# A change to a kernel

A Trainium2 kernel in raw Bass. Each change is traced through the code before it is run; then its result is given, and at the end why.

## The inputs

From the reference program:

~~~python
D_MODEL = 2048
BATCH = 1
SEQ = 512
DEPTH = 1
D_SSD = D_MODEL // 2
D_ATT = D_MODEL // 4
D_SC = D_MODEL // 4
D_MIX = D_SSD + D_ATT + D_SC
SSD_HEAD_DIM = 64
SSD_HEADS = D_SSD // SSD_HEAD_DIM
SSD_GROUPS = 2
SSD_HEADS_PER_GROUP = SSD_HEADS // SSD_GROUPS
SSD_STATE = 128
SSD_CONV = 4
SSD_CHUNK = 128
SSD_CONV_DIM = D_SSD + 2 * SSD_GROUPS * SSD_STATE
ATT_HEAD_DIM = 64
ATT_HEADS = D_ATT // ATT_HEAD_DIM
IDX_HEADS = 8
IDX_DIM = 64
TOPK_MAX = 256
Q_BLOCK = 128
REL_BUCKETS = 32
REL_MAX_DIST = 128
SC_GROUPS = 8
SC_CONV = 3
D_FF = 5632
FFN_CONV = 3
NORM_EPS = 1e-6
IN_SIZES = (D_SSD, SSD_CONV_DIM, SSD_HEADS,
            D_ATT, D_ATT, D_ATT,
            IDX_HEADS * IDX_DIM, IDX_DIM, IDX_HEADS,
            D_SC, D_SC, D_SC)
D_IN_PROJ = (D_SSD + SSD_CONV_DIM + SSD_HEADS + 3 * D_ATT
             + IDX_HEADS * IDX_DIM + IDX_DIM + IDX_HEADS + 3 * D_SC)
kernel_name = "hybrid_ssd_dsa_shortconv_block"
~~~

The reference program's inputs, by name, type and shape:

~~~text
x: float32 [1, 512, 2048]
norm_mix: float32 [1, 2048]
w_in: float32 [1, 2048, 6232]
ssd_conv_w: float32 [1, 4, 1536]
ssd_conv_b: float32 [1, 1536]
ssd_dt_bias: float32 [1, 16]
ssd_a_log: float32 [1, 16]
ssd_d: float32 [1, 16]
ssd_norm: float32 [1, 1024]
att_q_norm: float32 [1, 64]
att_k_norm: float32 [1, 64]
rel_bias: float32 [32, 8]
sc_conv_w: float32 [1, 3, 512]
w_out: float32 [1, 2048, 2048]
norm_ffn: float32 [1, 2048]
ffn_w_gate: float32 [1, 2048, 5632]
ffn_w_up: float32 [1, 2048, 5632]
ffn_conv_w: float32 [1, 3, 5632]
ffn_w_down: float32 [1, 5632, 2048]
~~~

## The kernel

This version passes the check below. Parts that the changes do not touch are left out, as marked.

~~~python
from contextlib import ExitStack
import numpy as np
import concourse.bass as bass
from concourse import mybir
P = 128
T = 512
D = 2048
KT = D // P
NCH = T // P
D_FF = 5632
FT = D_FF // P
FP = FT // 2
HT = T // 2
FK = KT // 2
KAPPA = [4, 5, 4, 5, 4]
PAIRS = [[0, 1, 2, 20], [3, 4, 5, 21, 6], [7, 8, 9, 10], [11, 12, 13, 14, 15], [16, 17, 18, 19]]
NCHUNK = len(KAPPA)
NPAIR = KT // 2
NUNIT = FT + NPAIR * NCHUNK
KMAX = max(KAPPA)
HEADS = 8
SSD_HEADS = 16
TOPK = 128
BUCKETS = 32
D_SSD, D_ATT, D_SC = 1024, 512, 512
OFF_Z = 0
OFF_XS = OFF_Z + D_SSD
OFF_B = OFF_XS + D_SSD
OFF_C = OFF_B + 256
OFF_DT = OFF_C + 256
OFF_Q = OFF_DT + SSD_HEADS
OFF_K = OFF_Q + D_ATT
OFF_V = OFF_K + D_ATT
OFF_QI = OFF_V + D_ATT
OFF_KI = OFF_QI + 512
OFF_WI = OFF_KI + 64
OFF_SCB = OFF_WI + 8
OFF_SCC = OFF_SCB + D_SC
OFF_SCH = OFF_SCC + D_SC
M_KI, M_DT, M_WI = 0, 64, 96
# ... lines 41 to 54 left out
TILES = proj_tiles()
NPROJ = len(TILES)
TILE_OF = {(kind, j): t for t, (kind, j, _) in enumerate(TILES)}
QN_OUT = 4 * NPROJ
TN_OUT = NPROJ
QN_END = QN_OUT + 4 * KT
NRAW, NW = 4, 8
A11, A12, A21, A22 = 0, 1, 2, 3
ACTS = [0, 1, 2, 6, 3, 5, 4]
B11, T1, T2, T3, T4, B22, B21 = 0, 1, 2, 3, 4, 5, 6
PC_NAMES = [("gmix", 16), ("gffn", 16), ("cw", 48), ("cb", 12), ("scw", 12), ("fcw", 132), ("dskip", 8),
            ("gssd", 8), ("gq", 1), ("gk", 1), ("dtb", 16), ("alog", 16), ("eps", 1)]
PC = {}
# ... lines 68 to 71 left out
NPC = _n
CM_NAMES = ["ident", "triu", "causal", "ones", "halves"]
NEG = -1.0e30
TAKEN = -3.0e38
EPS = 1e-6
IDX_AT = 4 * 5 + 2
TOPK_AT = IDX_AT + 4
ATT_AT = 4 * 17
SPLIT_AT = 4 * 46
XSUM_Q = 2
X_CUTS = [0, 1, 2, 4, 6, 8, 10, 12, 16]
SQ_AFTER = {7: 0, 9: 1, 11: 2, 13: 3, 15: 4}
SQ_LATE = {0: 5, 1: 6, 2: 7}
WARM = 3
N_IDX = 3 * HEADS
N_ROUND = 3 * (TOPK // 8)
N_ATT = HEADS * NCH
N_PAIR = N_ATT // 2
COPIES = 32
def att_unit(u):
    return 2 * (u // 8) + u % 2, (u % 8) // 2
# ... lines 93 to 96 left out
        kind, before, q = TILES[a // 4 - 1][0], TILES[a // 4 - 2][0], a % 4
# ... lines 98 to 112 left out
def hybrid_block(nc, xT, w_in, w_out, w_gu, w_dn, params, relb, cmats, onehot, bias_rows, acs_rows, x2_rows, act_hi, act_lo, out):
    F32, F32R = mybir.dt.float32, mybir.dt.float32r
    ALU = mybir.AluOpType
    ACT = mybir.ActivationFunctionType
    with ExitStack() as ctx:
        def sb(name, shape, dt=F32):
            return ctx.enter_context(nc.sbuf_tensor(name, shape, dt))
        def sem(name):
            return ctx.enter_context(nc.semaphore(name))
        KB = 1024
        def at(offset, name, shape, dt=F32):
            with ExitStack() as r:
                if offset:
                    r.enter_context(nc.sbuf_tensor(name + "_below", [P, offset // 4], F32))
                return r.enter_context(nc.sbuf_tensor(name, shape, dt))
        RING, SMALL = 96 * KB, 136 * KB
        WORK = SMALL + 5888
        EXTRA = WORK + 64 * KB
# ... lines 131 to 145 left out
        comb6 = at(EXTRA, "comb6", [P, 2, FK, HT], F32R)
        def yq(q, part):
            return WORK + (8 * (q % 4) + 32 * (q // 4) + 4 * part) * KB
        raw11 = at(RING, "raw11", [P, FK * P])
# ... lines 150 to 157 left out
        p16v = at(yq(3, 1) + KB, "p16v", [P, HT])
        p15v = at(yq(3, 1) + 2 * KB, "p15v", [P, HT])
        p12v = at(yq(3, 1) + 3 * KB, "p12v", [P, HT])
        gpad = at(yq(6, 1), "gpad", [P, T + 2])
        x2a = at(yq(7, 1), "x2a", [P, 2, T])
        upv = at(RING + 8 * KB, "upv", [P, T])
        act = [at(RING + 10 * KB + 8 * KB * i, f"act{i}", [P, 8, HT]) for i in range(2)]
        thi = at(RING + 26 * KB, "thi", [P, 7, HT], F32R)
        tlo = at(RING + 33 * KB, "tlo", [P, 7, HT], F32R)
        x2b = at(RING + 10 * KB, "x2b", [P, 8, T])
        x2c = at(yq(3, 1), "x2c", [P, 2, T])
        x2d = at(yq(6, 1), "x2d", [P, 2, T])
        tails = [yq(0, 0), yq(1, 0), yq(2, 0), yq(3, 0), yq(4, 0), yq(5, 0), yq(6, 0), yq(7, 0),
                 yq(0, 1), yq(2, 1), yq(4, 1), yq(1, 1), yq(5, 1), RING]
        fifth = [at(o + KMAX * P * 4, f"fifth{i}", [P, HT], F32R) for i, o in enumerate(tails)]
        ctx.enter_context(nc.sbuf_tensor("reserved", [P, (EXTRA + 16 * KB) // 4], F32))
        def C(name):
            return cm[:, CM_NAMES.index(name), :]
        def par(name, j=0, n=1):
            return pc[:, PC[name] + j:PC[name] + j + n]
        def wk(at, n):
            return work[:, at:at + n]
        qi = wk(0, 2048).rearrange("p (j t) -> p j t", j=4)
        relu = wk(2048, 1024).rearrange("p (j t) -> p j t", j=2)
        misc = wk(3072, 512)
        ki_hi = wk(3584, 512)
        vT = wk(3072, 1024).rearrange("p (j t) -> p j t", j=2)
        nsq = wk(4096, 1024).rearrange("p (j t) -> p j t", j=2)
# ... lines 186 to 194 left out
        small = 13952
# ... lines 196 to 233 left out
        ps = ctx.enter_context(nc.psum_tensor("ps", [P, 8, T], F32))
        def bank(i):
            return ps[:, i, :]
        def acc(t):
            return bank({2: 6, 3: 7}.get(t, t % 2))
# ... lines 239 to 271 left out
        loaded11, loaded12, loaded21 = sem("loaded11"), sem("loaded12"), sem("loaded21")
        loaded22 = [sem("loaded22_0"), sem("loaded22_1")]
        copied21 = sem("copied21")
        sum1_ready, sum2_ready, sum3_ready, sum4_ready = sem("sum1_ready"), sem("sum2_ready"), sem("sum3_ready"), sem("sum4_ready")
        f_hi, f_lo_pool, f_lo_dve, f_used = sem("f_hi"), sem("f_lo_pool"), sem("f_lo_dve"), sem("f_used")
        p1_copied, p1_full, x_read, z_read, y_read = sem("p1_copied"), sem("p1_full"), sem("x_read"), sem("z_read"), sem("y_read")
        p12_copied, mlp_step, up_part, up_early, tap0_done = sem("p12_copied"), sem("mlp_step"), sem("up_part"), sem("up_early"), sem("tap0_done")
        taps_done, f_silu, f_act = sem("taps_done"), sem("f_silu"), sem("f_act")
        t_sum, t_hi, t_lo, t_hi_stored, t_lo_stored = sem("t_sum"), sem("t_hi"), sem("t_lo"), sem("t_hi_stored"), sem("t_lo_stored")
        c_loaded = [sem(f"c_loaded{i}") for i in range(7)]
        x2_loaded = [sem(f"x2_loaded{i}") for i in range(NPAIR)]
        d_add = sem("d_add")
        out_stored = sem("out_stored")
        block = ctx.enter_context(nc.Block())
        class Chain:
            def __init__(self, eng, s):
                self.eng, self.s, self.n, self.base = eng, s, 0, 0
            def link(self, ins):
                self.n += 1
                ins.then_inc(self.s, 1)
                self.eng.wait_ge(self.s, self.base + self.n)
        def wait_tile(eng, t):
            eng.wait_ge(w_used, max(4 * (t + 1), 8))
        def wait_read(eng, t):
            eng.wait_ge(acc_read[t % 2], t // 2 + 1)
        def load_x(eng, i):
            a, b = X_CUTS[i], X_CUTS[i + 1]
            eng.dma_start(resid[:, a:b, :], xT[:, a:b, :]).then_inc(x_loaded[i], 16)
        def lin(u, a, b):
            return a * u + b if isinstance(u, int) else 4 * a * u[0] + (a * u[1] + b)
        def step(u, n):
            return u + n if isinstance(u, int) else (u[0], u[1] + n)
        def lane(u):
            return (u if isinstance(u, int) else u[1]) % 4
        def gate_up(u):
            return not isinstance(u, int) or u < FT
        def width(u):
            return P * (FK if gate_up(u) else KAPPA[(u - FT) // NPAIR])
        def slot(u, pos):
            return (3 * lane(u) + pos) % 4
        def twice(u):
            return u // 2 if isinstance(u, int) else 2 * u[0] + u[1] // 2
        def wide(first):
            return ps[:, first:first + 2, :].rearrange("p a t -> p (a t)")
        def stream(t):
            return bank(t)[:, 0:HT]
        def small(t):
            return bank(t)[:, HT:T]
        LEFT, RIGHT = 2, 4
        X, Z, Y, MLP = 6, 7, 1, 0
        late, early = slice(HT, T), slice(0, HT)
        def xbank(u):
            return stream(X if gate_up(u) or (u - FT) % 2 == 0 else MLP)
        HI, LO = 0, 1
        def block_of(b):
            return comb[:, b] if b < 6 else comb6
        def x2_tile(d):
            return (x2a[:, d, :] if d < 2 else x2b[:, d - 2, :] if d < 6 else x2c[:, d - 6, :] if d < 8 else x2b[:, d - 4, :] if d < 12
                    else x2d[:, d - 12, :] if d < 14 else upv[:, :] if d == 14 else sqsum[:, :])
        def pieces(c, b):
            half, pairs = 4 * (c % 2), PAIRS[c]
            run = [m for m in pairs[:4] if m < FP - 2]
            found = [(block_of(b)[:, part, half:half + len(run), :], store[b, :, run[0]:run[0] + len(run), :])
                     for part, store in ((HI, act_hi), (LO, act_lo))]
            if len(pairs) == 5:
                found += [(fifth[2 * b + part][:, :], store[b, :, pairs[4], :]) for part, store in ((HI, act_hi), (LO, act_lo))]
            return found
        def chunk_loads(c):
            return 16 * sum(len(pieces(i, 0)) for i in range(c + 1))
        def load_chunk(eng, c, pos):
            last = max(m for m in PAIRS[c] if m < FP - 2)
            eng.wait_ge(t_hi_stored, 16 * (last + 1))
            eng.wait_ge(t_lo_stored, 16 * (last + 1))
            for dst, src in pieces(c, ACTS[pos]):
                eng.dma_start(dst.bitcast(F32), src).then_inc(c_loaded[pos], 16)
        @block.sync
        def _(sp_):
            def load(slot, n, src, width):
                if not isinstance(n, int) or n >= NRAW:
                    sp_.wait_ge(lo_ready, n - NRAW + 1)
                sp_.dma_start(raw[:, slot % NRAW, 0:width], src).then_inc(raw_loaded[slot % NRAW], 16)
            for n in range(8):
                load(n, n, w_in[n % 2, :, n // 2 * T:(n // 2 + 1) * T], T)
# ... lines 355 to 359 left out
            for d in range(KT):
# ... lines 361 to 368 left out
                if d >= 3 and d + 1 < KT:
# ... lines 370 to 373 left out
                    sp_.dma_start(xring[:, i, :], xT[:, d + 1, :]).then_inc(xr_loaded[i], 16)
            def weights(u, block, dst, done):
                if gate_up(u):
                    src = w_gu[4 * u + block]
                else:
                    src = w_dn[4 * (u - FT) + block, :, 0:width(u)]
                sp_.dma_start(dst[:, 0:width(u)], src).then_inc(done, 16)
            def load_x2(p):
                if p == NPAIR - 1:
                    sp_.dma_start(upv[:, :], x2_rows[2 * p]).then_inc(x2_loaded[p], 16)
                    sp_.dma_start(sqsum[:, :], x2_rows[2 * p + 1]).then_inc(x2_loaded[p], 16)
                    return
                dst = {1: x2b[:, 0:2, :], 2: x2b[:, 2:4, :], 3: x2c[:, :, :], 4: x2b[:, 4:6, :], 5: x2b[:, 6:8, :], 6: x2d[:, :, :]}[p]
                sp_.dma_start(dst, x2_rows[2 * p:2 * p + 2].rearrange("d p t -> p d t")).then_inc(x2_loaded[p], 16)
            def unit(u):
                if u == 0:
# ... lines 390 to 433 left out
            for u in range(4, NUNIT):
                unit(u)
                c, pos = divmod(u - FT - 1 + NPAIR, NPAIR)
                if u > FT and c < NCHUNK and pos < 7:
                    sp_.wait_ge(f_used, 7 * (FT + NPAIR * (c - 1)))
                    load_chunk(sp_, c, pos)
        @block.gpsimd
        def _(pool):
            def low(slot, n, width):
                pool.wait_ge(hi_ready, n + 1)
                nc.gpsimd.tensor_tensor(wlo[:, slot % NW, 0:width], raw[:, slot % NRAW, 0:width],
                                        whi[:, slot % NW, 0:width].bitcast(F32), ALU.subtract).then_inc(lo_ready, 1)
# ... lines 446 to 450 left out
            def low_out(d):
                for q in range(4):
                    low(4 + q, QN_OUT + 4 * d + q, T)
            def low_h2(d):
                m = d // 2
                if d % 2 == 0:
                    pool.wait_ge(h2_hi, 3 * m + 1)
                    nc.gpsimd.tensor_tensor(comb[:, 0:2, LO, m, :], hst[:, 1:3, :], comb[:, 0:2, HI, m, :].bitcast(F32),
                                            ALU.subtract).then_inc(h2_lo_even, 1)
                else:
                    pool.wait_ge(h2_hi, 3 * m + (4 if d == KT - 1 else 3))
                    for b in (B22, B21):
                        ins = nc.gpsimd.tensor_tensor(block_of(b)[:, LO, m, :], hst[:, b + 1, :], block_of(b)[:, HI, m, :].bitcast(F32),
                                                      ALU.subtract)
                    ins.then_inc(h2_lo_odd, 1)
            def low_unit(u, pos, src):
                pool.wait_ge(f_hi, lin(u, 7, pos + 1))
                s, w = slot(u, pos), width(u)
                nc.gpsimd.tensor_tensor(flo[s][:, 0:w], src[:, 0:w], fhi[s][:, 0:w].bitcast(F32), ALU.subtract).then_inc(f_lo_pool, 1)
            def unit(n):
                low_unit(n, 3, raw12)
# ... lines 472 to 504 left out
        def _(pe):
            def quarter(slot, n, dst, src_hi, src_lo, ks, first, last, before=None):
                pe.wait_ge(lo_ready, n + 1)
                for i, k in enumerate(ks):
                    if before is not None:
                        before(k)
                    w = slice(i * P, (i + 1) * P)
                    s = slot % NW
                    nc.tensor.matmul(dst, whi[:, s, w], src_hi[:, k, :], start=first and i == 0, stop=False)
                    nc.tensor.matmul(dst, wlo[:, s, w], src_hi[:, k, :], start=False, stop=False)
                    ins = nc.tensor.matmul(dst, whi[:, s, w], src_lo[:, k, :], start=False,
                                           stop=last and i == len(ks) - 1)
                ins.then_inc(w_used, 1)
# ... lines 518 to 666 left out
                else:
                    pe.wait_ge(x2_sum, d)
                for q in range(4):
                    quarter(4 + q, QN_OUT + 4 * d + q, bank((TN_OUT + d) % 2), yhi, ylo, range(4 * q, 4 * q + 4), q == 0, q == 3,
                            (lambda k: pe.wait_ge(y_lo, k + 1)) if d == 0 else None)
            def product(u, pos, dst, fresh, before=None):
                b, s, n = ACTS[pos], slot(u, pos), width(u) // P
                half = 0 if gate_up(u) else 4 * ((u - FT) // NPAIR % 2)
                for k in range(n):
                    if before is not None:
                        before(k)
                    w = slice(k * P, (k + 1) * P)
                    if gate_up(u):
                        both = block_of(b)[:, :, k, :]
                        nc.tensor.matmul(dst[:, 0:HT], flo[s][:, w], both[:, HI, :], start=fresh and k == 0, stop=False, skip_group_check=True)
                        ins = nc.tensor.matmul(dst, fhi[s][:, w], both, start=False, stop=k == n - 1, skip_group_check=True)
                        continue
                    if k == 4:
                        high, low = fifth[2 * b][:, :], fifth[2 * b + 1][:, :]
                    elif u < FT + NPAIR and k == 3:
                        high, low = thi[:, b, :], tlo[:, b, :]
                    else:
                        high, low = block_of(b)[:, HI, half + k, :], block_of(b)[:, LO, half + k, :]
                    nc.tensor.matmul(dst, fhi[s][:, w], high, start=fresh and k == 0, stop=False, skip_group_check=True)
                    nc.tensor.matmul(dst, flo[s][:, w], high, start=False, stop=False, skip_group_check=True)
                    ins = nc.tensor.matmul(dst, fhi[s][:, w], low, start=False, stop=k == n - 1, skip_group_check=True)
                ins.then_inc(f_used, 1)
            def gate_up_unit(n):
                first = n == 0
                pe.wait_ge(f_lo_pool, lin(n, 5, 1))
                if not first:
                    pe.wait_ge(x_read, lin(n, 1, 0))
                product(n, 0, bank(X), True, (lambda k: pe.wait_ge(h2_lo_even, k + 1)) if first else None)
                pe.wait_ge(f_lo_dve, lin(n, 2, 1))
                if not first:
                    pe.wait_ge(z_read, lin(n, 2, 0))
                product(n, 1, bank(Z), True)
                pe.wait_ge(f_lo_dve, lin(n, 2, 2))
                if first:
                    pe.wait_ge(h2_lo_t, FK)
                    pe.wait_ge(x2_sum, KT)
                else:
                    pe.wait_ge(y_read, lin(n, 3, 0))
                product(n, 2, bank(Y), True)
                if first:
                    pe.wait_ge(x2_sum, KT + 1)
                    nc.tensor.matmul(bank(MLP), C("ones"), sqsum[:, :], start=True, stop=True).then_inc(r2_sum, 1)
                    pe.wait_ge(h2_lo_odd, FK)
                pe.wait_ge(f_lo_pool, lin(n, 5, 2))
                pe.wait_ge(p1_full, lin(n, 1, 1))
                product(n, 3, bank(X), False)
                pe.wait_ge(f_lo_pool, lin(n, 5, 3))
                if first:
                    pe.wait_ge(h2_lo_t, FK + 1)
                pe.wait_ge(y_read, lin(n, 3, 1))
                product(n, 4, bank(Y), False)
                pe.wait_ge(f_lo_pool, lin(n, 5, 4))
                pe.wait_ge(z_read, lin(n, 2, 1))
                product(n, 5, bank(Z), False)
                pe.wait_ge(f_lo_pool, lin(n, 5, 5))
                pe.wait_ge(y_read, lin(n, 3, 2))
                product(n, 6, bank(Y), False)
            def down_unit(n):
                v, c = n - FT, (n - FT) // NPAIR
                for pos in range(7):
                    if v % NPAIR == 0:
                        pe.wait_ge(c_loaded[pos], chunk_loads(c))
                    if v in (0, NPAIR) and pos == 0:
                        pe.wait_ge(t_lo, FP - 1 + c)
                    if pos in (1, 2):
                        pe.wait_ge(f_lo_dve, 2 * n + pos)
                    else:
                        pe.wait_ge(f_lo_pool, 5 * n + (pos - 1 if pos else 1))
                    if pos == 0:
                        if v == 0:
                            pe.wait_ge(x_read, FT)
                        elif v == 1:
                            pe.wait_ge(f_act, FT)
                        else:
                            pe.wait_ge(d_add, 7 * (v - 1))
                    if pos == 1:
                        pe.wait_ge(d_add, 7 * (v - 1) + 6) if v else pe.wait_ge(z_read, 2 * FT)
                    if pos == 2:
                        pe.wait_ge(d_add, 7 * v + 1)
                    if pos == 3 and v == 0:
                        pe.wait_ge(y_read, 3 * FT)
                    if pos == 4:
                        pe.wait_ge(d_add, 7 * v + 3)
                    if pos == 5:
                        pe.wait_ge(d_add, 7 * v + 2)
                    if pos == 6:
                        pe.wait_ge(d_add, 7 * v + 5)
                    dst = stream(Z) if pos in (1, 5) else stream(Y) if pos == 3 else xbank(n)
                    product(n, pos, dst, pos in (0, 1, 3))
            for n in range(4):
                gate_up_unit(n)
            with pe.Fori(1, FT // 4 - 1) as i:
                for r in range(4):
                    gate_up_unit((i, r))
            for n in range(FT - 4, FT):
                gate_up_unit(n)
            for n in range(FT, NUNIT):
                down_unit(n)
        @block.scalar
        def _(sc):
            ch_ = Chain(sc, act_step)
            A = nc.scalar.activation
            def high(slot, n, loads, width=T):
                sc.wait_ge(raw_loaded[slot % NRAW], 16 * loads)
                if not isinstance(n, int) or n >= NW:
                    sc.wait_ge(w_used, n - NW + 1)
                A(whi[:, slot % NW, 0:width], raw[:, slot % NRAW, 0:width], ACT.Copy).then_inc(hi_ready, 1)
            def rsqrt(dst, src, scale, done, load=True):
                if load:
                    nc.scalar.preload_act_table_set("natural_log_exp_and_others")
                ch_.link(A(dst, src, ACT.Ln, bias=par("eps"), scale=scale))
                A(dst, dst, ACT.Exp, scale=-0.5).then_inc(done, 1)
            def side(t, q):
                a = 4 * t + q
# ... lines 786 to 795 left out
                if kind == "conv" and q == (2 if j < 4 else 1):
# ... lines 797 to 800 left out
                    ci = 8 + j if j < 4 else j - 4
                    A(dst, cacc, ACT.Silu, bias=par("cb", ci)).then_inc(conv_silu, 1)
                if (t, q) == (2, XSUM_Q):
                    sc.wait_ge(x_sum, 1)
# ... lines 805 to 891 left out
            def split_high(k):
                if k == 0:
                    sc.wait_ge(y_done, 8)
                    sc.wait_ge(gn_done, 4)
                if 4 <= k < 8:
                    sc.wait_ge(gn_done, k + 1)
                if k == 12:
                    sc.wait_ge(sc_done, 3)
                if k == 15:
                    sc.wait_ge(sc_done, 4)
                A(yhi[:, k, :], resid[:, k, :], ACT.Copy).then_inc(y_hi, 1)
# ... lines 903 to 905 left out
            def square(p):
                if p >= 2:
                    sc.wait_ge(x_acc, 2 * p - 2)
                A(wide(2 + 2 * (p % 2)), resid[:, 2 * p:2 * p + 2, :].rearrange("p a t -> p (a t)"), ACT.Square).then_inc(x_sq, 1)
# ... lines 910 to 932 left out
            def high_out(d):
                for q in range(4):
                    n = QN_OUT + 4 * d + q
                    sc.wait_ge(raw_loaded[q], 16 * (n // 4 + 1))
                    sc.wait_ge(w_used, n - 3)
                    A(whi[:, 4 + q, :], raw[:, q, :], ACT.Copy).then_inc(hi_ready, 1)
            def residual(d):
# ... lines 940 to 942 left out
                if d % 2 == 0:
# ... lines 944 to 948 left out
                    sc.wait_ge(h2_t, d + 1)
                    A(comb[:, 0:2, HI, m, :], hst[:, 1:3, :], ACT.Copy).then_inc(h2_hi, 1)
                else:
                    if m:
# ... lines 953 to 955 left out
                    if d == KT - 1:
                        sc.wait_ge(h2_t, d + 1)
                        A(comb[:, T2, HI, m, :], hst[:, T2 + 1, :], ACT.Copy).then_inc(h2_hi, 1)
                        sc.wait_ge(sum2_ready, 1)
                        high_unit(0, 2, wide(LEFT))
                        sc.wait_ge(h2_t, d + 2)
                        A(comb[:, T3:B22, HI, m, :], hst[:, T3 + 1:B22 + 1, :], ACT.Copy).then_inc(h2_hi, 1)
                    else:
                        sc.wait_ge(h2_t, d + 1)
                        A(comb[:, 2:5, HI, m, :], hst[:, 3:6, :], ACT.Copy).then_inc(h2_hi, 1)
                    for b in (B22, B21):
                        ins = A(block_of(b)[:, HI, m, :], hst[:, b + 1, :], ACT.Copy)
                    ins.then_inc(h2_hi, 1)
            def high_unit(u, pos, src):
                g = 7 * u + pos if isinstance(u, int) else 4
                if g < 4:
                    sc.wait_ge(w_used, QN_END - 3 + g)
                else:
                    sc.wait_ge(f_used, lin(u, 7, pos - 3))
                s, w = slot(u, pos), width(u)
                A(fhi[s][:, 0:w], src[:, 0:w], ACT.Copy).then_inc(f_hi, 1)
            def copy_a21(u):
                sc.wait_ge(loaded21, lin(u, 16, 16))
                if u != 0:
                    sc.wait_ge(sum4_ready, lin(u, 1, 0))
                A(wide(LEFT)[:, 0:width(u)], raw21[:, 0:width(u)], ACT.Copy).then_inc(copied21, 1)
            def high_p1(u):
                sc.wait_ge(loaded11, lin(u, 16, 16))
                high_unit(u, 0, raw11)
            def high_p5(u):
                sc.wait_ge(sum1_ready, lin(u, 1, 1))
                high_unit(u, 1, wide(RIGHT))
            def first_tap(j):
                weight = pc[:, bass.ds(lin(j, 3, PC["fcw"] + 2), 1)] if not isinstance(j, int) else par("fcw", 3 * j + 2)
                sc.wait_ge(x_read, lin(j, 1, 1))
                sc.wait_ge(z_read, lin(j, 2, 2))
                sc.wait_ge(up_early, lin(j, 1, 1))
                A(bank(MLP), gpad[:, 2:], ACT.Copy, scale=weight).then_inc(tap0_done, 1)
            def pair_of(n):
                return (n - 3) // 2 if isinstance(n, int) else 2 * n[0] + (n[1] - 3) // 2
            def unit(n):
# ... lines 997 to 1008 left out
                if gate_up(n):
                    sc.wait_ge(f_used, lin(n, 7, 1))
                    if n != 0:
                        sc.wait_ge(up_part, lin(n, 2, 0))
                    A(p1v[:, :], stream(X), ACT.Copy).then_inc(p1_copied, 1)
                if n != 0 and (gate_up(n) or n == FT):
                    first_tap(step(n, -1))
# ... lines 1016 to 1067 left out
            def store(p, done):
                sc.wait_ge(d_add, 7 * done)
                for d in (2 * p, 2 * p + 1):
                    sc.dma_start(out[d], x2_tile(d)).then_inc(out_stored, 16)
# ... lines 1072 to 1093 left out
        def _(ve):
            V = nc.vector
            ch_ = Chain(ve, vec)
            rounds_of = topk_rounds()
            def newton(r, t, total, n):
                ch_.link(V.scalar_tensor_tensor(t, total, EPS * n, r, ALU.add, ALU.mult))
                ch_.link(V.scalar_tensor_tensor(t, t, -0.5 / n, r, ALU.mult, ALU.mult))
                ch_.link(V.scalar_tensor_tensor(r, t, 1.5, r, ALU.add, ALU.mult))
# ... lines 1102 to 1316 left out
            def add_square(p):
                two = 2 + 2 * (p % 2)
                ve.wait_ge(x_sq, p + 1)
                for i in range(2):
                    if p or i:
                        ve.wait_ge(x_acc, 2 * p + i)
                        V.tensor_tensor(sqsum[:, :], bank(two + i), sqsum[:, :], ALU.add).then_inc(x_acc, 1)
                    else:
                        V.tensor_copy(sqsum[:, :], bank(two)).then_inc(x_acc, 1)
# ... lines 1326 to 1340 left out
            def residual(d):
                m, x, b = d // 2, xring[:, d % 4, :], bank((TN_OUT + d) % 2)
                ve.wait_ge(xr_loaded[d % 4], 16 * (d // 4 + 1))
                ve.wait_ge(w_used, QN_OUT + 4 * d + 4)
                V.tensor_tensor(x, b, x, ALU.add).then_inc(x2_add, 1)
# ... lines 1346 to 1363 left out
            def h2_low(d):
                m = d // 2
                if d == KT - 1:
                    ve.wait_ge(h2_hi, 3 * m + 2)
                    V.tensor_tensor(comb[:, T2, LO, m, :], hst[:, T2 + 1, :], comb[:, T2, HI, m, :].bitcast(F32), ALU.subtract).then_inc(h2_lo_t, 1)
                    low_s2(0)
                    ve.wait_ge(h2_hi, 3 * m + 3)
                    V.tensor_tensor(comb[:, T3:B22, LO, m, :], hst[:, T3 + 1:B22 + 1, :], comb[:, T3:B22, HI, m, :].bitcast(F32),
                                    ALU.subtract).then_inc(h2_lo_t, 1)
                    return
                ve.wait_ge(h2_hi, 3 * m + 2)
                V.tensor_tensor(comb[:, 2:5, LO, m, :], hst[:, 3:6, :], comb[:, 2:5, HI, m, :].bitcast(F32), ALU.subtract).then_inc(h2_lo_t, 1)
            def square_sum(d):
                ve.wait_ge(x2_sq, d + 1)
                ve.wait_ge(x2_sum, d + 1)
                V.tensor_tensor(sqsum[:, :], sqsum[:, :], bank((TN_OUT + d) % 2), ALU.add).then_inc(x2_sum, 1)
            def sum1(u):
                w = width(u)
                ve.wait_ge(loaded22[lane(u) % 2], 16 * (twice(u) + 1) if isinstance(u, int) else 32 * u[0] + 16 * (u[1] // 2 + 1))
                ve.wait_ge(copied21, lin(u, 1, 1))
                V.tensor_tensor(wide(RIGHT)[:, 0:w], wide(LEFT)[:, 0:w], raw22[lane(u) % 2][:, 0:w], ALU.add).then_inc(sum1_ready, 1)
            def sum3_(u):
                w = width(u)
                ve.wait_ge(loaded11, lin(u, 16, 16))
                if u == 0:
                    ve.wait_ge(w_used, QN_END - 2)
                else:
                    ve.wait_ge(f_lo_pool, lin(u, 5, -2))
                V.scalar_tensor_tensor(sum3[:, 0:w], wide(LEFT)[:, 0:w], -1.0, raw11[:, 0:w], ALU.mult, ALU.add).then_inc(sum3_ready, 1)
            def low_s1(u):
                s, w = slot(u, 1), width(u)
                ve.wait_ge(sum1_ready, lin(u, 1, 1))
                ve.wait_ge(f_hi, lin(u, 7, 2))
                V.tensor_tensor(flo[s][:, 0:w], wide(RIGHT)[:, 0:w], fhi[s][:, 0:w].bitcast(F32), ALU.subtract).then_inc(f_lo_dve, 1)
            def sum2(u):
                w = width(u)
                ve.wait_ge(loaded11, lin(u, 16, 16))
                ve.wait_ge(sum3_ready, lin(u, 1, 1))
                V.tensor_tensor(wide(LEFT)[:, 0:w], wide(RIGHT)[:, 0:w], raw11[:, 0:w], ALU.subtract).then_inc(sum2_ready, 1)
            def low_s2(u):
                s, w = slot(u, 2), width(u)
                ve.wait_ge(sum2_ready, lin(u, 1, 1))
                ve.wait_ge(f_hi, lin(u, 7, 3))
                V.tensor_tensor(flo[s][:, 0:w], wide(LEFT)[:, 0:w], fhi[s][:, 0:w].bitcast(F32), ALU.subtract).then_inc(f_lo_dve, 1)
            def sum4_(u):
                w = width(u)
                ve.wait_ge(loaded12, lin(u, 16, 16))
                if u == 0:
                    ve.wait_ge(w_used, QN_END - 2)
                else:
                    ve.wait_ge(f_lo_pool, lin(u, 5, -1))
                V.scalar_tensor_tensor(sum4[:, 0:w], wide(LEFT)[:, 0:w], -1.0, raw12[:, 0:w], ALU.mult, ALU.add).then_inc(sum4_ready, 1)
            def up_late(j):
                ve.wait_ge(f_used, lin(j, 7, 7))
                ve.wait_ge(p1_full, lin(j, 1, 1))
                V.tensor_tensor(upv[:, late], stream(Y), p1v[:, :], ALU.add).then_inc(up_part, 1)
                ve.wait_ge(up_part, lin(j, 2, 2))
                V.tensor_tensor(small(Y), small(Y), upv[:, late], ALU.add).then_inc(mlp_step, 1)
                ve.wait_ge(mlp_step, lin(j, 6, 6))
                V.tensor_tensor(upv[:, late], small(Y), sqsum[:, late], ALU.mult).then_inc(y_read, 1)
            def tap(j, i):
                weight = pc[:, bass.ds(lin(j, 3, PC["fcw"] + 2 - i), 1)] if not isinstance(j, int) else par("fcw", 3 * j + 2 - i)
                if i == 1:
                    ve.wait_ge(tap0_done, lin(j, 1, 1))
                else:
                    ve.wait_ge(taps_done, lin(j, 2, 1))
                V.scalar_tensor_tensor(bank(MLP), gpad[:, 2 - i:2 - i + T], weight, bank(MLP), ALU.mult, ALU.add).then_inc(taps_done, 1)
            def activate(j):
                half, buf = lane(j) % 2, act[lane(j) // 2]
                ve.wait_ge(f_silu, lin(j, 1, 1))
                ve.wait_ge(y_read, lin(j, 3, 3))
                if half == 0 and (not isinstance(j, int) or j >= 4):
                    ve.wait_ge(t_lo, j // 2 - 1 if isinstance(j, int) else 2 * j[0] + (j[1] // 2 - 1))
                dst = buf[:, 6:8, :] if half else buf[:, 0:2, :]
                V.tensor_tensor(dst.rearrange("p a t -> p (a t)"), bank(MLP), upv[:, :], ALU.mult).then_inc(f_act, 1)
            def act_sums(n, i):
                buf = act[lane(step(n, -2)) // 2]
                done = lin(n, 2, -4)
                if i == 0:
                    ve.wait_ge(f_act, lin(n, 1, 0))
                    V.tensor_tensor(buf[:, 2, :], buf[:, 0, :], buf[:, 1, :], ALU.subtract).then_inc(t_sum, 1)
                    V.tensor_tensor(buf[:, 4, :], buf[:, 6, :], buf[:, 0, :], ALU.subtract).then_inc(t_sum, 1)
                if i == 1:
                    ve.wait_ge(t_sum, lin(n, 2, -4 + 1))
                    V.tensor_tensor(buf[:, 3, :], buf[:, 6, :], buf[:, 2, :], ALU.subtract).then_inc(t_sum, 1)
                if i == 2:
                    ve.wait_ge(t_sum, lin(n, 2, -4 + 3))
                    V.tensor_tensor(buf[:, 5, :], buf[:, 7, :], buf[:, 3, :], ALU.subtract).then_inc(t_sum, 1)
            def gate_up_unit(n):
# ... lines 1453 to 1459 left out
                ve.wait_ge(p1_copied, lin(n, 1, 1))
                V.tensor_tensor(p1v[:, :], small(X), p1v[:, :], ALU.add).then_inc(p1_full, 1)
                ve.wait_ge(f_used, lin(n, 7, 2))
                ve.wait_ge(p1_full, lin(n, 1, 1))
                V.tensor_tensor(p15v[:, :], stream(Z), p1v[:, :], ALU.add).then_inc(mlp_step, 1)
                ve.wait_ge(mlp_step, lin(n, 6, 1))
                V.tensor_tensor(p15v[:, :], small(Z), p15v[:, :], ALU.add).then_inc(z_read, 1)
                if not first:
                    tap(step(n, -1), 1)
                    tap(step(n, -1), 2)
                ve.wait_ge(f_used, lin(n, 7, 3))
                V.tensor_tensor(p16v[:, :], stream(Y), p1v[:, :], ALU.add).then_inc(mlp_step, 1)
                ve.wait_ge(mlp_step, lin(n, 6, 2))
                V.tensor_tensor(p16v[:, :], small(Y), p16v[:, :], ALU.add).then_inc(y_read, 1)
                sum1(step(n, 1))
                if first:
# ... lines 1476 to 1479 left out
                ve.wait_ge(p12_copied, lin(n, 1, 1))
                V.tensor_tensor(small(X), small(X), p12v[:, :], ALU.add).then_inc(mlp_step, 1)
                if not first:
                    ve.wait_ge(taps_done, lin(n, 2, 0))
                ve.wait_ge(mlp_step, lin(n, 6, 3))
                V.tensor_tensor(gpad[:, 2 + HT:2 + T], small(X), sqsum[:, late], ALU.mult).then_inc(x_read, 1)
                sum3_(step(n, 1))
                if not first:
# ... lines 1488 to 1495 left out
                if not first:
                    ve.wait_ge(f_act, lin(n, 1, 0))
                V.tensor_tensor(upv[:, early], stream(Y), p15v[:, :], ALU.add).then_inc(up_part, 1)
                ve.wait_ge(up_part, lin(n, 2, 1))
                V.tensor_tensor(stream(MLP), small(Y), upv[:, early], ALU.add).then_inc(y_read, 1)
                ve.wait_ge(y_read, lin(n, 3, 2))
                V.tensor_tensor(upv[:, early], stream(MLP), sqsum[:, early], ALU.mult).then_inc(up_early, 1)
                low_s1(step(n, 1))
                if pair:
                    act_sums(n, 1)
                ve.wait_ge(f_used, lin(n, 7, 6))
                V.tensor_tensor(p16v[:, :], stream(Z), p16v[:, :], ALU.add).then_inc(mlp_step, 1)
                ve.wait_ge(mlp_step, lin(n, 6, 4))
                V.tensor_tensor(small(Z), small(Z), p16v[:, :], ALU.add).then_inc(mlp_step, 1)
                ve.wait_ge(mlp_step, lin(n, 6, 5))
                V.tensor_tensor(gpad[:, 2:2 + HT], small(Z), sqsum[:, early], ALU.mult).then_inc(z_read, 1)
                sum2(step(n, 1))
                if pair:
                    act_sums(n, 2)
            def accumulate(v, i, d, cols, src):
                ve.wait_ge(f_used, 7 * (FT + v) + i)
                y = x2_tile(2 * (v % NPAIR) + d)[:, cols]
                V.tensor_tensor(y, src, y, ALU.add).then_inc(d_add, 1)
            def down_unit(n):
                v = n - FT
                more, tail = n < NUNIT - 1, v == 0
                if tail:
                    up_late(n - 1)
                else:
                    accumulate(v - 1, 7, 1, late, xbank(n - 1))
                low_s2(n)
                if v < NPAIR:
                    ve.wait_ge(x2_loaded[v], 16 if v < NPAIR - 1 else 32)
                accumulate(v, 1, 0, late, xbank(n))
                sum4_(n)
                accumulate(v, 2, 1, early, stream(Z))
                if tail:
                    tap(n - 1, 1)
                    tap(n - 1, 2)
                accumulate(v, 3, 0, early, xbank(n))
                if more:
                    sum1(n + 1)
                if tail:
                    activate(n - 1)
                ve.wait_ge(d_add, 7 * v + 1)
                accumulate(v, 4, 0, late, stream(Y))
                if more:
                    sum3_(n + 1)
                if tail:
                    act_sums(n, 0)
                ve.wait_ge(d_add, 7 * v + 2)
                accumulate(v, 5, 1, early, xbank(n))
                if more:
                    low_s1(n + 1)
                if tail:
                    act_sums(n, 1)
                ve.wait_ge(d_add, 7 * v + 3)
                accumulate(v, 6, 0, early, stream(Z))
                if more:
                    sum2(n + 1)
                if tail:
                    act_sums(n, 2)
            V.memset(sqsum[:, :], 0.0).then_inc(x2_sum, 1)
            for d in range(KT - 1):
                residual(d)
                h2_sums(d)
                if d % 2:
                    h2_low(d)
                square_sum(d)
            sum1(0)
# ... lines 1566 to 1582 left out
def bucket_of(dist):
    n = np.maximum(dist, 0)
    exact = BUCKETS // 2
    large = exact + (np.log(np.maximum(n, exact).astype(np.float32) / np.float32(exact))
                     / np.float32(np.log(128 / exact)) * (BUCKETS - exact)).astype(np.int32)
    return np.where(n < exact, n, np.minimum(large, BUCKETS - 1))
def constants():
    i = np.arange(P)
    r, c = i[:, None], i[None, :]
    m = {"ident": r == c, "triu": r <= c, "causal": np.where(c > r, NEG, 0.0),
         "ones": np.ones((P, P)), "halves": (r // 64) == (c // 64)}
    cm = np.stack([np.asarray(m[n], np.float32) for n in CM_NAMES], axis=1)
    oh = np.zeros((BUCKETS, 512), np.float32)
    oh[bucket_of(255 - np.arange(384)), np.arange(384)] = 1.0
    oh[BUCKETS - 1, 384:] = 1.0
    return np.ascontiguousarray(cm), oh
def lay_out(x, norm_mix, w_in, ssd_conv_w, ssd_conv_b, ssd_dt_bias, ssd_a_log, ssd_d, ssd_norm, att_q_norm, att_k_norm,
# ... lines 1600 to 1605 left out
    for kind, j, at in TILES:
# ... lines 1607 to 1614 left out
    def tiles(blocks):
        return np.ascontiguousarray(np.stack([b.reshape(-1, P, P).transpose(1, 0, 2).reshape(P, -1) for b in blocks]))
    a["w_in"] = tiles(cols)
    a["w_out"] = tiles([w_out[0][:, d * P:(d + 1) * P] for d in range(KT)])
    def quads(left, right, pairs):
        even = [slice(2 * m * P, (2 * m + 1) * P) for m in pairs]
        odd = [slice((2 * m + 1) * P, (2 * m + 2) * P) for m in pairs]
        blocks = []
        for w, rows in ((left, even), (left, odd), (right, even), (right, odd)):
            b = np.concatenate([w[r] for r in rows], axis=1)
            blocks.append(np.pad(b, ((0, 0), (0, (-b.shape[1]) % (P * (FK if len(pairs) == FK else KMAX))))))
        return blocks
    def column(w, j):
        return w[:, j * P:(j + 1) * P]
# ... lines 1629 to 1633 left out
    def put(name, v):
        pc[:, PC[name]:PC[name] + v.shape[1]] = v
    def taps(v):
        k = v.shape[0]
        return v.reshape(k, -1, P).transpose(2, 1, 0).reshape(P, -1)
# ... lines 1639 to 1646 left out
    put("gq", np.tile(att_q_norm[0], 2)[:, None])
    put("gk", np.tile(att_k_norm[0], 2)[:, None])
    put("dtb", np.tile(ssd_dt_bias[0][None, :], (P, 1)))
    put("alog", np.tile(ssd_a_log[0][None, :], (P, 1)))
# ... lines 1651 to 1655 left out
def kernel(**inputs):
# ... lines 1657 to 1661 left out
    args = [nc.dram_tensor(n, v.shape, f32, kind="ExternalInput").ap() for n, v in arrays.items()]
    bias_rows = nc.dram_tensor("bias_rows", (COPIES, HEADS, 384), f32, kind="Internal").ap()
    acs_rows = nc.dram_tensor("acs_rows", (SSD_HEADS, NCH, P), f32, kind="Internal").ap()
    x2_rows = nc.dram_tensor("x2_rows", (KT, P, T), f32, kind="Internal").ap()
    act_hi = nc.dram_tensor("act_hi", (7, P, FP, HT), f32, kind="Internal").ap()
    act_lo = nc.dram_tensor("act_lo", (7, P, FP, HT), f32, kind="Internal").ap()
    out = nc.dram_tensor("outT", (KT, P, T), f32, kind="ExternalOutput").ap()
# ... lines 1669 to 1672 left out
~~~

## The check

Each version is built for the chip and then run in the instruction-level simulator with its race detector on. The run must end, and the outputs must be finite and agree with the reference within bounds. A version can fail by a data race, a semaphore race, a deadlock, NaN or inf, wrong values, a read of memory that it has not written, or a refusal by the build. The simulator fills memory that was never written with NaN and refuses most reads of bytes that still belong to an earlier tile. The race detector takes semaphore waits and drains, with what follows from them, as order. Queue order serves between TensorE's matmuls and transposes, except in the row-tile case below; on another engine it does not order a compute instruction's write after an earlier compute instruction's read, whatever the distance. It also counts as data races, when nothing orders them, two engines on one PSUM bank and 32-partition quadrant, reads included; two matmuls from different row tiles of one tiling mode into one bank and quadrant; and two Pool instructions in which different Q7 cores both read or both write the same 16 partitions, the cores being counted from each operand's start partition. A wait on an engine's compute instruction covers its earlier compute instructions. Most reads of SBUF or PSUM bytes last written under another tensor's name are refused, padding included.

## Change 1, to the kernel above

~~~diff
--- before.py
+++ after.py
@@ -168,8 +168,10 @@
         x2c = at(yq(3, 1), "x2c", [P, 2, T])
         x2d = at(yq(6, 1), "x2d", [P, 2, T])
         tails = [yq(0, 0), yq(1, 0), yq(2, 0), yq(3, 0), yq(4, 0), yq(5, 0), yq(6, 0), yq(7, 0),
-                 yq(0, 1), yq(2, 1), yq(4, 1), yq(1, 1), yq(5, 1), RING]
+                 yq(0, 1), yq(1, 1), yq(2, 1), yq(4, 1), RING, RING + 4 * KB]
         fifth = [at(o + KMAX * P * 4, f"fifth{i}", [P, HT], F32R) for i, o in enumerate(tails)]
+        fifth_both = [at(a + KMAX * P * 4, f"fifth_both{i}", [P, 2, (b - a) // 4], F32R)[:, :, 0:HT]
+                      for i, (a, b) in enumerate(zip(tails[0::2], tails[1::2]))]
         ctx.enter_context(nc.sbuf_tensor("reserved", [P, (EXTRA + 16 * KB) // 4], F32))
         def C(name):
             return cm[:, CM_NAMES.index(name), :]
@@ -281,6 +283,7 @@
         c_loaded = [sem(f"c_loaded{i}") for i in range(7)]
         x2_loaded = [sem(f"x2_loaded{i}") for i in range(NPAIR)]
         d_add = sem("d_add")
+        d_part = mlp_step
         out_stored = sem("out_stored")
         block = ctx.enter_context(nc.Block())
         class Chain:
@@ -307,6 +310,8 @@
             return not isinstance(u, int) or u < FT
         def width(u):
             return P * (FK if gate_up(u) else KAPPA[(u - FT) // NPAIR])
+        def merged(u):
+            return gate_up(u) or KAPPA[(u - FT) // NPAIR] == KMAX
         def slot(u, pos):
             return (3 * lane(u) + pos) % 4
         def twice(u):
@@ -321,7 +326,7 @@
         X, Z, Y, MLP = 6, 7, 1, 0
         late, early = slice(HT, T), slice(0, HT)
         def xbank(u):
-            return stream(X if gate_up(u) or (u - FT) % 2 == 0 else MLP)
+            return X if gate_up(u) or (u - FT) % 2 == 0 else MLP
         HI, LO = 0, 1
         def block_of(b):
             return comb[:, b] if b < 6 else comb6
@@ -676,8 +681,8 @@
                     if before is not None:
                         before(k)
                     w = slice(k * P, (k + 1) * P)
-                    if gate_up(u):
-                        both = block_of(b)[:, :, k, :]
+                    if merged(u):
+                        both = fifth_both[b] if k == 4 else block_of(b)[:, :, half + k, :]
                         nc.tensor.matmul(dst[:, 0:HT], flo[s][:, w], both[:, HI, :], start=fresh and k == 0, stop=False, skip_group_check=True)
                         ins = nc.tensor.matmul(dst, fhi[s][:, w], both, start=False, stop=k == n - 1, skip_group_check=True)
                         continue
@@ -756,8 +761,8 @@
                         pe.wait_ge(d_add, 7 * v + 2)
                     if pos == 6:
                         pe.wait_ge(d_add, 7 * v + 5)
-                    dst = stream(Z) if pos in (1, 5) else stream(Y) if pos == 3 else xbank(n)
-                    product(n, pos, dst, pos in (0, 1, 3))
+                    dst = Z if pos in (1, 5) else Y if pos == 3 else xbank(n)
+                    product(n, pos, bank(dst) if merged(n) else stream(dst), pos in (0, 1, 3))
             for n in range(4):
                 gate_up_unit(n)
             with pe.Fori(1, FT // 4 - 1) as i:
@@ -1515,7 +1520,12 @@
             def accumulate(v, i, d, cols, src):
                 ve.wait_ge(f_used, 7 * (FT + v) + i)
                 y = x2_tile(2 * (v % NPAIR) + d)[:, cols]
-                V.tensor_tensor(y, src, y, ALU.add).then_inc(d_add, 1)
+                if merged(FT + v):
+                    V.tensor_tensor(y, small(src), y, ALU.add).then_inc(d_part, 1)
+                    ve.wait_ge(d_part, parts_before(v) + i)
+                V.tensor_tensor(y, stream(src), y, ALU.add).then_inc(d_add, 1)
+            def parts_before(v):
+                return 6 * FT + 7 * sum(merged(FT + w) for w in range(v))
             def down_unit(n):
                 v = n - FT
                 more, tail = n < NUNIT - 1, v == 0
@@ -1528,7 +1538,7 @@
                     ve.wait_ge(x2_loaded[v], 16 if v < NPAIR - 1 else 32)
                 accumulate(v, 1, 0, late, xbank(n))
                 sum4_(n)
-                accumulate(v, 2, 1, early, stream(Z))
+                accumulate(v, 2, 1, early, Z)
                 if tail:
                     tap(n - 1, 1)
                     tap(n - 1, 2)
@@ -1538,7 +1548,7 @@
                 if tail:
                     activate(n - 1)
                 ve.wait_ge(d_add, 7 * v + 1)
-                accumulate(v, 4, 0, late, stream(Y))
+                accumulate(v, 4, 0, late, Y)
                 if more:
                     sum3_(n + 1)
                 if tail:
@@ -1550,7 +1560,7 @@
                 if tail:
                     act_sums(n, 1)
                 ve.wait_ge(d_add, 7 * v + 3)
-                accumulate(v, 6, 0, early, stream(Z))
+                accumulate(v, 6, 0, early, Z)
                 if more:
                     sum2(n + 1)
                 if tail:
~~~

### Trace

1. The diff, in order.
- `tails`: entries 9 to 13 change. They become `yq(1,1)`, `yq(2,1)`, `yq(4,1)`, `RING`, `RING + 4 KB`.
- New SBUF tensors `fifth_both0..6`, shape `[P, 2, (b-a)//4]`, over each pair of tails, cut to `0:HT`.
- `d_part = mlp_step`, a second name for one semaphore.
- New `merged(u)`: true for gate/up units and for chunks with KAPPA 5 (chunks 1 and 3).
- `xbank` returns a bank number.
- `product`: the two-matmul form now runs for `merged(u)` and takes `fifth_both[b]` at `k == 4`.
- `down_unit` on PE: a merged unit writes the whole bank, others the first half.
- `accumulate`: a second add from `small(src)` with a wait on `d_part`; `parts_before` counts; call sites pass bank numbers.

2. Placement of `fifth_both`. `yq(q,part)` is WORK + (8(q%4) + 32(q//4) + 4 part) KB.
- Pairs from WORK, in KB: (0,8), (16,24), (32,40), (48,56), (4,12), (20,36). The seventh pair is (RING, RING+4).
- Steps are 8, 8, 8, 8, 8, 16 and 4 KB, all positive, so half 0 lands on `fifth[2b]` and half 1 on `fifth[2b+1]`.
- The tensor at WORK+48 spans 50.5 to 66.5 KB from WORK, which stays below EXTRA+16 KB, already reserved.
- Addresses and spans are sound.

3. Do the new tail places collide in time? The entry at RING+4 KB covers 6.5 to 7.5 KB from RING. The tensor based there is in left-out lines, so its name is not settled. The first write of a fifth is for chunk 1, at u = FT+1, after `wait_ge(f_used, 7 * FT)`. Every gate/up product has then run, which needed all the splits of those units. Down weights are at most 5·128·4 = 2560 bytes wide, and the fifth starts at 2560. No collision is seen in the printed lines.

4. Semaphore counts. Each gate/up unit increments `mlp_step` six times: p15v, p16v, small(X), p16v again, small(Z), and small(Y) in `up_late`. The last `up_late(FT-1)` runs at the head of `down_unit(FT)`. At v = 8, i = 1: `parts_before(8)` = 6·44 + 0 = 264, and the wait is for 265, met by the add just issued. At v = 9, i = 7 of v = 8 comes first and waits for 271; then i = 1 waits for 264 + 7 + 1 = 272. At v = 24, `parts_before` is 264 + 56 = 320, right after chunk 1's seven adds for each of its eight units. All increments are on VectorE, each followed by its wait. The counts close.

5. PSUM in merged down units. Position 0 starts with `flo` into columns 0:HT with the start flag. The Trainium skill's PSUM page states that this clears the has_written bits of the whole bank over the written quadrants, so the following 512-column matmul accumulates on the first half and overwrites the second. Position 2 adds to the same bank without a start. Both bank halves are read by `accumulate` before its `d_add` increment, and PE waits on `d_add` (7v+1 before position 2, for example). No PE access overlaps the new `small(src)` read. Each VectorE add has one PSUM input and one SBUF input, which is legal. The write of `y` by the first add is waited for before the second reads it. For v = 0..7 and 16..23 the old form remains.

6. Arithmetic in merged down units. `flo`·high goes to the first half, `fhi`·high to the first half, `fhi`·low to the second. `accumulate` adds small and then stream. The sum equals the old three-matmul sum, provided both halves of `both` hold the high and low values. For k < 4, `block_of(b)[:, :, half + k, :]` gives HI then LO. This closes.

7. `k == 4` inside `product` for a gate/up unit. The guard is `if merged(u)`, and `merged` begins with `gate_up(u)`. `width(u)` is P·FK = 1024, so n = 8 and k runs 0 to 7. At k = 4 the line `both = fifth_both[b] if k == 4 else ...` selects `fifth_both[b]`, whereas the old line selected `block_of(b)[:, :, 4, :]`. Is anything excluding gate/up from this choice? No term in the conditional tests `gate_up`; `half` is 0 and has no effect on it.

8. First trip. Unit 0, position 0: b = ACTS[0] = 0, dst = bank 6. For k = 0..3 the operand is `comb[:, 0, :, k, :]`. At k = 4 the first matmul's moving operand is `fifth_both[0][:, 0, :]`, SBUF at WORK+2560 bytes, and the second reads also WORK+8 KB+2560. Nothing has written `fifth_both0`: a search of all printed writers finds none under that name, and even the `fifth0` DMAs start only at u = FT+1. Those bytes lie in the WORK region, last written, if at all, under other tensors' names. The check refuses such a read, and unwritten bytes would be NaN. This happens on every schedule, as PE reaches k = 4 of its first gate/up product.

9. Is the same true in the intended place? In chunk 1, `pieces` still writes `fifth[2 * b + part][:, :]`, named `fifth{i}`, and `load_chunk` issues those DMAs. `product` at k = 4 now reads `fifth_both[b]`, named `fifth_both{i}`. The bytes match by step 2, and `c_loaded[pos]` at `chunk_loads(1)` orders them, so there is no race. But the name of the last writer differs from the reader's, which the check refuses. This would be a second fault of the same kind even if step 8 were absent.

10. Could a race precede it? The stray read at unit 0 covers bytes below which weight splits or y tiles may sit; their placement is in left-out lines, so an unordered write against it is possible. It is not certain, while the refusal comes as the matmul executes. Wrong values would need the read to be allowed. A build refusal has no ground: the operand is `[P, 2, HT]`, F32R, with the same dimensions as the old one and stepping partitions only in dim 0. Nothing in the waits points at a deadlock.

11. Forecast. First fault: the matmul at k = 4 of gate/up unit 0 reads `fifth_both0`, which no instruction has written under that name. Second: chunk 1's fifth pair, written as `fifth{i}` and read as `fifth_both{i}`. A race around the stray read is only possible. The expected failure is a refused read of memory not written or belonging to another tile.

Verdict before the run: it reads memory that it has not written, or goes out of bounds (chance of passing: 2 in 100).

### Result

The version read memory that it had not written, or went out of bounds.

~~~text
RuntimeError: Attempt to read data for sbuf tensor fifth_both0 (id: 123) accessed memory that's potentially conflicting with
  - fhi0 (line 127, 
~~~

## Trying a fix

Steps 7 and 8 found this fault: the message names `fifth_both0`, read over bytes that conflict with `fhi0` (the message is cut after line 127). Step 9 found the second one. The repair must keep gate/up units on `block_of(b)` and make the chunk loads write through `fifth_both`.

~~~diff
--- before.py
+++ after.py
@@ -340,5 +340,5 @@
                      for part, store in ((HI, act_hi), (LO, act_lo))]
             if len(pairs) == 5:
-                found += [(fifth[2 * b + part][:, :], store[b, :, pairs[4], :]) for part, store in ((HI, act_hi), (LO, act_lo))]
+                found += [(fifth_both[b][:, part, :], store[b, :, pairs[4], :]) for part, store in ((HI, act_hi), (LO, act_lo))]
             return found
         def chunk_loads(c):
@@ -683,5 +683,5 @@
                     w = slice(k * P, (k + 1) * P)
                     if merged(u):
-                        both = fifth_both[b] if k == 4 else block_of(b)[:, :, half + k, :]
+                        both = fifth_both[b] if k == 4 and not gate_up(u) else block_of(b)[:, :, half + k, :]
                         nc.tensor.matmul(dst[:, 0:HT], flo[s][:, w], both[:, HI, :], start=fresh and k == 0, stop=False, skip_group_check=True)
                         ins = nc.tensor.matmul(dst, fhi[s][:, w], both, start=False, stop=k == n - 1, skip_group_check=True)
~~~

Gate/up products read `block_of(b)` at `k == 4` again, and the fifth pair is written and read under one name at unchanged addresses, with the same number of loads for `chunk_loads`. The main risk is a check that takes the gap between the two halves of `fifth_both` as part of the read, since other tensors own those bytes. A smaller risk is a left-out occupant of `RING + 4 * KB`. The `d_part` counts close, so passing is likely. Chance of passing: 80 in 100.

The patched version passed the check.

The run confirms that both hunks together pass: the gap between the halves of `fifth_both` is not taken as part of a read, and the tail at `RING + 4 * KB` raised no conflict. Neither hunk was tested alone, and the patched version was not run on a chip. The patch cures the fault and gives up nothing of the change. In `product`, the later branch `if k == 4:` that reads `fifth[2 * b]` can no longer be reached and could go.

## Why change 1 failed

The check's text decides the case: most reads of bytes last written under another tensor's name are refused, and this matmul's was. Before the change, `if gate_up(u):` took `block_of(b)` for every k, and the fifth pair was written and read as `fifth`.

A chip would be harmed (not run): every gate/up product would multiply foreign bytes in place of pair 4.

The trace in hindsight. The forecast was right, and by the real cause. Steps 7 and 8 decided it, and both hold: the missing `gate_up` term, then the read at k == 4 of unit 0.

Step 5 is incomplete: "For v = 0..7 and 16..23 the old form remains" omits v = 32 to 39, since `KAPPA[4]` is 4. The counts 264, 265, 271, 272 and 320, the 50.5 to 66.5 KB span and the pair distances recompute as written.

Step 10 left open which tiles lie under the stray read; the message names one of them. Steps 3 and 10 leaned on left-out placements. Step 9's second fault was never run by itself; the patched version mends it together with the first. Its two names covered identical bytes, so it concerned only the checker.

To carry over. When a branch condition is widened to admit a second kind of unit, run each special index inside it for the original kind too: here k == 4 had a special meaning for down units only. When a new tensor is laid over old ones for a combined read, this check also wants the last writer of its bytes to use its name; a chip sees only the bytes and their order.
